# A change to a kernel

A Trainium2 kernel in raw Bass. Each change is traced through the code before it is run; then its result is given, and at the end why.

## The inputs

From the reference program:

~~~python
D_MODEL = 1024
BATCH = 1
SEQ = 2048
DEPTH = 1
CTX_LEN = 256
GRID_W = 64
D_INNER = 2 * D_MODEL
W_POOL = D_INNER // 2
W_SSD = D_INNER - W_POOL
POOL_WINDOWS = (2, 4, 8, 16)
N_POOL_GROUPS = len(POOL_WINDOWS)
POOL_GROUP_W = W_POOL // N_POOL_GROUPS
SSD_HEADDIM = 64
SSD_HEADS = W_SSD // SSD_HEADDIM
SSD_GROUPS = 4
SSD_HEADS_PER_GROUP = SSD_HEADS // SSD_GROUPS
D_STATE = 128
D_CONV = 4
CONV_LEFT = D_CONV // 2
CHUNK = 128
N_DIR = 2
GN = SSD_GROUPS * D_STATE
CONV_DIM = W_SSD + 2 * GN
OFF_POOL_Z = W_POOL
OFF_SSD_Z = 2 * W_POOL
OFF_XBC = 2 * W_POOL + W_SSD
OFF_DT = OFF_XBC + CONV_DIM
PROJ_DIM = OFF_DT + N_DIR * SSD_HEADS
EPS = 1e-6
_first_inputs = first_inputs
_narrow_inputs = first_inputs
CHUNK_2 = 64
D_MIX = D_MODEL
D_LRU = D_MIX // 2
D_ATTN = D_MIX - D_LRU
HEAD_DIM = 64
N_ATTN_HEADS = D_ATTN // HEAD_DIM
LRU_BLOCKS = 8
LRU_BLOCK_W = D_LRU // LRU_BLOCKS
CONV_W = 4
LRU_C = 8.0
Q_BLOCK = 128
N_IN = 2 * D_LRU + 4 * D_ATTN + N_ATTN_HEADS
def setup_inputs(seed=0):
    out = dict(first_inputs(seed))
    for name, value in second_inputs(seed + 1).items():
        if name != "x":
            out[name + "_2"] = value
    return out
def setup_inputs(seed=0):
    import zlib
    import numpy as np
    out = dict(_drawn_inputs(seed))
    spreads = {}
    factors = {'conv_b': 8.0, 'd_skip': 8.0, 'ssd_norm_w': 2.71, 'b_gate_a_2': 3.339}
    for name, (base, spread) in spreads.items():
        noise = np.random.default_rng([zlib.crc32(name.encode()), seed]).standard_normal(out[name].shape)
        drawn = base * np.exp(spread * noise) if base else spread * noise
        out[name] = __import__('jax').numpy.asarray(drawn.astype(out[name].dtype))
    for name, factor in factors.items():
        out[name] = (out[name] * factor).astype(out[name].dtype)
    return out
~~~

## The kernel

This version passes the check below. Parts that the changes do not touch are left out, as marked.

~~~python
from contextlib import ExitStack, contextmanager
import numpy as np
import concourse.bass as bass
from concourse import mybir
ALU = mybir.AluOpType
ACT = mybir.ActivationFunctionType
AX_X = mybir.AxisListType.X
F32 = mybir.dt.float32
F32R = mybir.dt.float32r
P = 128
D = 1024
KT = D // P
# ... lines 13 to 16 left out
CH = 512
NCH = SEQ // CH
EPS = 1e-6
W_HALF = 1024
HEADS, GROUPS, HPG, HD, NS = 16, 4, 4, 64, 128
# ... lines 22 to 44 left out
        before = self.base + self.local
# ... lines 46 to 51 left out
class Kit:
    def __init__(self, nc):
        self.nc, self.in_use = nc, []
    def sbuf(self, ctx, name, shape, dt=F32):
        return ctx.enter_context(self.nc.sbuf_tensor(name, shape, dt))
    def psum(self, ctx, name, shape):
        return ctx.enter_context(self.nc.psum_tensor(name, shape, F32))
# ... lines 59 to 71 left out
def softplus(v, step, exp, out, x, t):
    step(v.scalar_tensor_tensor(t[0], x, -1.0, x, ALU.mult, ALU.min))
    exp()
    step(v.tensor_scalar(t[1], t[0], 2.0, None, ALU.add))
# ... lines 76 to 79 left out
    for c in LOG1P_ODD[1:]:
        step(v.scalar_tensor_tensor(t[2], t[2], c, t[1], ALU.add, ALU.mult))
    step(v.scalar_tensor_tensor(t[2], t[2], 1.0, t[0], ALU.add, ALU.mult))
    step(v.tensor_scalar(t[0], x, 0.0, None, ALU.max))
    step(v.scalar_tensor_tensor(out, t[2], 2.0, t[0], ALU.mult, ALU.add))
# ... lines 85 to 88 left out
def front(nc, kit, a, s):
# ... lines 90 to 119 left out
    with ExitStack() as ctx:
# ... lines 121 to 156 left out
        S = k.sems("p1_", ("c_in", "silu_c", "mod_used", "mod", "square", "root", "xn", "turned_x", "full_a", "full_v",
                           "hi", "lo", "w_hi", "w_lo", "chunk", "read", "conv", "act", "pool", "pads", "turned", "group_read",
                           "tok_out", "act_out", "raw_out", "d_out", "inv_in", "half_used", "grow", "g_out", "b_in",
                           "mod2", "dt_in", "ask", "exp", "adt", "acum", "acum_read", "wst_ready", "r_turned", "r_hi", "r_lo",
                           "dec_out", "weighted", "summed", "state"))
# ... lines 162 to 164 left out
        x_in = [k.sem(f"p1_x_loaded{n}") for n in range(2)]
# ... lines 166 to 169 left out
        with nc.Block() as block:
            @block.sync
            def _(sp):
# ... lines 173 to 176 left out
                def load_x(t):
                    if t >= 2:
                        sp.wait_ge(S["xn"], t - 1)
                    sp.dma_start(xt[t % 2], a["x"][t * P:(t + 1) * P, :] if t < LT
                                 else a["ctx"][(t - LT) * P:(t - LT + 1) * P, :]).then_inc(x_in[t % 2], 16)
# ... lines 182 to 295 left out
            def _(act):
                def norm(t):
                    n = t % 2
                    act.wait_ge(x_in[n], 16 * (t // 2 + 1))
# ... lines 300 to 417 left out
            def _(v):
                def step(ins):
                    dve.mark(ins)
                    v.wait_ge(dve.sem, dve.value)
# ... lines 422 to 426 left out
                def affine(t):
# ... lines 428 to 431 left out
                    for q in range(4):
                        ins = v.tensor_scalar(tiles(full[n])[:, 4 + q, :], tiles(turn_bank(n)[1])[:, q, :], mA[:, which, 4 + q:5 + q],
                                              mS[:, which, 4 + q:5 + q], ALU.mult, ALU.add)
# ... lines 435 to 462 left out
                def conv(b):
# ... lines 464 to 468 left out
                    step(v.tensor_scalar(acc[:, 0:W], raw[:, 0:W], tap(0), s.cols1[:, V_CONVB + b:V_CONVB + b + 1],
                                         ALU.mult, ALU.add))
                    for q in range(1, 3):
                        step(v.scalar_tensor_tensor(acc[:, 0:W], raw[:, q:q + W], tap(q), acc[:, 0:W], ALU.mult, ALU.add))
                    v.scalar_tensor_tensor(acc[:, 0:W], raw[:, 3:3 + W], tap(3), acc[:, 0:W],
                                           ALU.mult, ALU.add).then_inc(S["conv"], 1)
                def pool(b):
# ... lines 476 to 484 left out
                    def spans(dst, src, n, cut):
# ... lines 486 to 488 left out
                        step(v.tensor_tensor(cut(dst, 8, n + 7), cut(src, 0, n - 1), cut(src, 1, n), ALU.add))
                        half = 2
                        while half < win:
                            step(v.tensor_tensor(cut(dst, 0, n + 8 - half), cut(dst, 0, n + 8 - half),
                                                 cut(dst, half, n + 8), ALU.add))
# ... lines 494 to 501 left out
                def gate_rows():
                    v.wait_ge(S["half_used"], 32)
                    v.wait_ge(S["b_in"], 16)
                    v.tensor_tensor(grow.rearrange("p (m c) -> p m c", c=CH), PS[0:3, 4:8, :],
                                    brow.rearrange("p (m c) -> p m c", c=CH), ALU.add).then_inc(S["grow"], 1)
                def shifts2():
                    v.wait_ge(S["half_used"], 16)
                    v.tensor_tensor(s.mod2[:, 0, :], psC2[:, 0:KT, 2], s.cols2[:, V2_BADA:V2_BADA + KT], ALU.add)
                    step(v.tensor_tensor(s.mod2[:, 1, :], psC2[:, KT:2 * KT, 2], s.cols2[:, V2_BADA + KT:V2_BADA + 2 * KT], ALU.add))
                    v.tensor_scalar(s.mod2[:, 1, :], s.mod2[:, 1, :], 1.0, None, ALU.add).then_inc(S["mod2"], 1)
# ... lines 512 to 514 left out
                def time_steps():
                    v.wait_ge(S["dt_in"], 64)
                    step(v.tensor_tensor(rows_of(xr), rows_of(xr), bias[:].unsqueeze(1).to_broadcast([P, TT, NDH]), ALU.add))
# ... lines 518 to 539 left out
                def advance(j):
# ... lines 541 to 551 left out
                    v.tensor_tensor(new.rearrange("p (b c) -> p b c", b=2), new.rearrange("p (b c) -> p b c", b=2), PS[:, 6:8, :],
                                    ALU.add).then_inc(S["state"], 1)
# ... lines 554 to 559 left out
                for w in range(2):
                    v.tensor_tensor(mS[:, w, :], psC[:, 0:KT, w], s.cols1[:, V_BADA:V_BADA + KT], ALU.add)
                    step(v.tensor_tensor(mA[:, w, :], psC[:, KT:2 * KT, w], s.cols1[:, V_BADA + KT:V_BADA + 2 * KT], ALU.add))
                    v.scalar_tensor_tensor(mA[:, w, :], mA[:, w, :], 1.0, s.cols1[:, V_NORM:V_NORM + KT],
                                           ALU.add, ALU.mult).then_inc(S["mod"], 1)
# ... lines 565 to 603 left out
            def _(pe):
# ... lines 605 to 609 left out
                def gate_cols(j):
# ... lines 611 to 614 left out
                    for q in range(KT):
                        mm = pe.matmul(PS[0:3, 4 + (m // 4 + 1) % 4, m % 4 * P:(m % 4 + 1) * P], sc3[:, q, :], wl[j % 3][:, q, :],
                                       start=(q == 0), stop=(q == KT - 1), skip_group_check=True)
                    mm.then_inc(S["half_used"], 1)
                def turn_x(t):
# ... lines 620 to 624 left out
                    for q in range(KT):
                        mm = pe.transpose(tiles(banks[q // 4])[:, q % 4, :], xn[t % 2][:, q * P:(q + 1) * P], s.ident[:])
# ... lines 627 to 637 left out
                def turn(b, gs):
                    src = act_b if b < DT or (b >= ZS and place(b) == "act") else raw
                    for g in gs:
# ... lines 641 to 651 left out
                        for q in range(4 if g < 4 else CT):
                            at = tile_cols(4 * g + q)
                            mm = pe.transpose(bank[:, q, :], src[:, at], s.ident[:])
                        mm.then_inc(S["turned"], 1)
                def state_sum(j):
# ... lines 657 to 659 left out
                    for g in range(GROUPS):
                        mm = pe.matmul(PS[:, 6 + g // 2, g % 2 * 256:(g % 2 + 1) * 256], st_b[j % 2][:, g * NS:(g + 1) * NS],
                                       st_x[j % 2][:, g * 256:(g + 1) * 256], start=True, stop=True, skip_group_check=True)
                    mm.then_inc(S["summed"], 1)
                def rows_turned():
                    pe.wait_ge(S["acum_read"], 2)
                    for q in range(4):
                        for j in range(4):
                            mm = pe.transpose(tiles(PS[0:NDH, 4 + q, :])[:, j, :], rows_of(acum)[:, 4 * q + j, :], s.ident[:])
# ... lines 669 to 732 left out
def ssd(nc, kit, a, s, w):
    NC = LT
    with ExitStack() as ctx:
        sb = lambda *args: kit.sbuf(ctx, *args)
        some = lambda name, count, shape: [sb(f"{name}{n}", shape) for n in range(count)]
        lndt, eac, wst, cdec = (sb("y_" + n, [P, LT, NDH]) for n in ("lndt", "eac", "wst", "cdec"))
        dskip = sb("y_dskip", [P, HEADS])
        hf, hb = some("y_hf", 2, [P, W_HALF]), some("y_hb", 2, [P, W_HALF])
        dec_f, dec_b = some("y_decay_f", 3, [P, HEADS, P]), sb("y_decay_b", [P, HEADS, P])
        xs, bt, zt = some("y_xs", 2, [P, W_HALF]), some("y_b", 2, [P, GROUPS * NS]), sb("y_z", [P, W_HALF])
        bT, cT = some("y_bT", 2, [P, GROUPS, P]), some("y_cT", 4, [P, GROUPS, P])
        seg_r, seg_l = sb("y_seg_r", [10, NDH * P], F32R), sb("y_seg_l", [10, 8, P], F32R)
        xw, xk, cb = sb("y_xw", [P, W_HALF]), sb("y_xskip", [P, W_HALF]), some("y_cb", 2, [P, GROUPS, P])
        y, tmp = some("y_out", 2, [P, W_HALF]), sb("y_tmp", [P, W_HALF])
        tri_r, ident_r = sb("y_masks_r", [P, 2, P], F32R), sb("y_ident", [P, P], F32R)
        piece = sb("y_w_piece", [P, D])
        psE = kit.psum(ctx, "psSeg", [P, 2, 4, P])
        psCB = psE[:, 1]
        psS, psY, psO = (kit.psum(ctx, n, [P, W_HALF]) for n in ("psSt", "psY", "psO"))
        k = kit
        S = k.sems("y_", ("cb", "cb_copied", "weighted", "summed", "state", "seg", "exp", "skip",
                          "merged", "decays", "inside", "off_f", "off_f_read", "forward", "off_b", "off_b_read", "summed_y",
                          "gated", "const", "rows_in", "masks_in", "const_in", "seg_in", "z_in", "w_in", "w_gated", "w_hi",
                          "w_lo"))
        bT_in, bt_in, x_in, h_in, y_out = ([k.sem(f"y_{what}{n}") for n in range(2)] for what in
                                           ("bT_loaded", "b_loaded", "xs_loaded", "hb_loaded", "stored"))
        cT_in = [k.sem(f"y_cT_loaded{n}") for n in range(4)]
        dve = Tally(k.sem("y_dve_chain"))
        tokens = lambda t, c: t[c * P:(c + 1) * P, :]
        cols = lambda t, c: t.rearrange("g n l -> n g l")[:, :, c * P:(c + 1) * P]
        part = lambda t, c, d: t[:, c, d * HEADS:(d + 1) * HEADS]
        with nc.Block() as block:
            @block.sync
            def _(sp):
                def load_bT(c):
                    sp.dma_start(bT[c % 2][:], cols(a["bT"], c)).then_inc(bT_in[c % 2], 16)
                def load_cT(c):
                    sp.dma_start(cT[c % 4][:], cols(a["cT"], c)).then_inc(cT_in[c % 4], 16)
                def load_bt(c):
                    sp.dma_start(bt[c % 2][:], tokens(a["b_tok"], c)).then_inc(bt_in[c % 2], 16)
                def load_xs(c):
                    sp.dma_start(xs[c % 2][:], tokens(a["xs_tok"], c)).then_inc(x_in[c % 2], 16)
                def load_hb(c):
                    sp.dma_start(hb[c % 2][:], a["h_bwd"][c]).then_inc(h_in[c % 2], 16)
                for n, mask in enumerate((a["causal_turned"], a["causal"])):
                    sp.dma_start(tmp[:, n * P:(n + 1) * P], mask).then_inc(S["masks_in"], 16)
                load_bT(0)
                load_cT(0)
                for n, t in enumerate((lndt, eac, wst, cdec)):
                    sp.dma_start(t[:].rearrange("p t h -> p (t h)"), a["ssd_rows"][n][:, 0:LT * NDH]).then_inc(S["rows_in"], 16)
                sp.dma_start(dskip[:], a["d_skip"].partition_broadcast(P)).then_inc(S["rows_in"], 16)
                sp.dma_start(hf[0][:], a["h_fwd"]).then_inc(S["rows_in"], 16)
                load_xs(0)
                load_bt(0)
                load_bT(1)
                load_cT(1)
                load_xs(1)
                load_bt(1)
                load_cT(2)
                for c in range(2):
                    load_hb(c)
                sp.dma_start(w.gate[:], a["gate_rows"][0:1, :].partition_broadcast(P)).then_inc(S["rows_in"], 16)
                sp.wait_ge(S["cb"], 1)
                load_bT(2)
                for c in range(NC):
                    if c + 3 < NC:
                        sp.wait_ge(S["cb"], c + 2)
                        load_bT(c + 3)
                        if c >= 1:
                            sp.wait_ge(S["off_b"], c)
                        load_cT(c + 3)
                    if c + 2 < NC - 1:
                        sp.wait_ge(S["summed"], c + 1)
                        load_bt(c + 2)
                    if c % 2 == 0:
                        if c >= 2:
                            sp.wait_ge(S["w_lo"], c // 2)
                        sp.dma_start(piece[:], a["w_out"][:, c // 2, :]).then_inc(S["w_in"], 16)
                    if c >= 1:
                        sp.wait_ge(S["gated"], c)
                        sp.dma_start(tokens(a["g_tok"], c - 1), y[(c - 1) % 2][:]).then_inc(y_out[(c - 1) % 2], 16)
# ... lines 814 to 819 stand in the diff
                        load_hb(c + 2)
                sp.wait_ge(S["gated"], NC)
                sp.dma_start(tokens(a["g_tok"], NC - 1), y[(NC - 1) % 2][:]).then_inc(y_out[(NC - 1) % 2], 16)
                for n in range(2):
                    sp.wait_ge(y_out[n], 16 * NC // 2)
            @block.gpsimd
            def _(g):
                def weighted(c):
                    g.wait_ge(x_in[c % 2], 16 * (c // 2 + 1))
                    if c >= 1:
                        g.wait_ge(S["summed"], c)
                    g.tensor_tensor(by_head(xw[:]), by_head(xs[c % 2][:]), heads_of(part(wst, c, 0)),
                                    ALU.mult).then_inc(S["weighted"], 1)
# ... lines 833 to 839 stand in the diff
                    g.wait_ge(S["z_in"], 16 * (c + 1))
                    g.tensor_tensor(y[c % 2][:], y[c % 2][:], zt[:], ALU.mult).then_inc(S["gated"], 1)
                def load_rows(c):
                    both = a["acum_rows"][:, c:c + 1]
                    g.dma_start(seg_r[0:2, :], both.rearrange("m o h l -> m (o h l)")).then_inc(S["seg_in"], 16)
                    for m in range(2):
                        g.dma_start(seg_l[2 + 4 * m:6 + 4 * m],
                                     both[m].rearrange("o (q j) l -> j (o q) l", j=4)).then_inc(S["seg_in"], 16)
                g.dma_start(seg_r[:], a["seg_r"]).then_inc(S["const_in"], 16)
                g.dma_start(seg_l[:], a["seg_l"]).then_inc(S["const_in"], 16)
                g.wait_ge(S["const_in"], 32)
                load_rows(0)
                g.wait_ge(S["rows_in"], 112)
                weighted(0)
                skip(0)
                g.wait_ge(S["seg"], 8)
                load_rows(1)
                g.wait_ge(S["seg"], 16)
                load_rows(2)
                for c in range(NC):
                    if c + 1 < NC - 1:
                        weighted(c + 1)
                    if c >= 1:
                        gated(c - 1)
                    if c % 2 == 1:
                        g.wait_ge(S["w_in"], 16 * (c // 2 + 1))
                        g.tensor_tensor(piece[:], piece[:], w.gate[:], ALU.mult).then_inc(S["w_gated"], 1)
                    if c + 1 < NC:
                        skip(c + 1)
                    if c + 3 < NC:
                        g.wait_ge(S["seg"], 8 * (c + 3))
                        load_rows(c + 3)
                gated(NC - 1)
            @block.scalar
            def _(act):
                def copied(c):
                    act.wait_ge(S["cb"], c + 1)
                    if c >= 2:
                        act.wait_ge(S["decays"], c - 1)
                    act.activation(cb[c % 2][:], psCB, ACT.Copy).then_inc(S["cb_copied"], 1)
                def exponentials(c):
                    for q in range(8):
                        act.wait_ge(S["seg"], 8 * c + q + 1)
                        if q == 0 and c >= 3:
                            act.wait_ge(S["inside"], c - 2)
                        if q == 4 and c >= 1:
                            act.wait_ge(S["merged"], c)
                        out = dec_f[c % 3] if q < 4 else dec_b
                        for j in range(4):
                            h = 4 * q + j
                            ins = act.activation(out[:, h % HEADS, :], psE[:, q % 2, j, :], ACT.Exp, bias=lndt[:, c, h:h + 1])
                        ins.then_inc(S["exp"], 1)
                act.wait_ge(S["rows_in"], 112)
                for c in range(2):
                    copied(c)
                    exponentials(c)
                for c in range(NC):
                    if c + 2 < NC:
                        copied(c + 2)
                        exponentials(c + 2)
                    if c % 2 == 1:
                        q = c // 2
                        act.wait_ge(S["w_gated"], q + 1)
                        act.activation(w.hi[:, q, :], piece[:], ACT.Copy,
                                       scale=s.cols1[:, V_PSCALE + q:V_PSCALE + q + 1]).then_inc(S["w_hi"], 1)
            @block.vector
            def _(v):
                def step(ins):
                    dve.mark(ins)
                    v.wait_ge(dve.sem, dve.value)
                def state(c):
                    if c >= 1:
                        v.wait_ge(S["summed_y"], c)
                    step(v.tensor_tensor(by_head(tmp[:]), by_head(hf[c % 2][:]), heads_of(part(cdec, c, 0)), ALU.mult))
                    v.wait_ge(S["summed"], c + 1)
                    if c >= 1:
                        v.wait_ge(S["off_f"], c)
                    v.tensor_tensor(hf[(c + 1) % 2][:], tmp[:], psS[:], ALU.add).then_inc(S["state"], 1)
                    v.wait_ge(S["state"], c + 1)
                def decays(c):
                    v.wait_ge(S["exp"], 8 * c + 8)
                    v.tensor_tensor(dec_f[c % 3][:], dec_f[c % 3][:], dec_b[:], ALU.add).then_inc(S["merged"], 1)
                    v.wait_ge(S["merged"], c + 1)
                    v.wait_ge(S["cb_copied"], c + 1)
                    m = dec_f[c % 3][:].rearrange("p (g q) l -> p g q l", g=GROUPS)
                    v.tensor_tensor(m, m, cb[c % 2][:].unsqueeze(2).to_broadcast([P, GROUPS, HPG, P]),
                                    ALU.mult).then_inc(S["decays"], 1)
                def forward(c):
                    v.wait_ge(S["off_f"], c + 1)
                    if c >= 2:
                        v.wait_ge(y_out[c % 2], 16 * (c // 2))
                    v.tensor_tensor(by_head(y[c % 2][:]), by_head(psO[:]), heads_of(part(eac, c, 0)),
                                    ALU.mult).then_inc(S["off_f_read"], 1)
                    v.wait_ge(S["off_f_read"], c + 1)
                    v.wait_ge(S["inside"], c + 1)
                    v.tensor_tensor(y[c % 2][:], y[c % 2][:], psY[:], ALU.add).then_inc(S["forward"], 1)
                def backward(c):
                    v.wait_ge(S["off_b"], c + 1)
                    v.tensor_tensor(by_head(tmp[:]), by_head(psO[:]), heads_of(part(eac, c, 1)),
# ... lines 939 to 945 stand in the diff
                v.wait_ge(S["const"], 2)
                decays(0)
                v.wait_ge(S["rows_in"], 112)
                for c in range(NC):
                    if c < NC - 1:
                        state(c)
                        decays(c + 1)
                    forward(c)
                    backward(c)
                    if c % 2 == 1:
                        q = c // 2
                        v.wait_ge(S["w_hi"], q + 1)
                        v.scalar_tensor_tensor(w.lo[:, q, :], piece[:], s.cols1[:, V_PSCALE + q:V_PSCALE + q + 1],
                                               w.hi[:, q, :].bitcast(F32), ALU.mult, ALU.subtract).then_inc(S["w_lo"], 1)
            @block.tensor
            def _(pe):
                def products(c):
                    pe.wait_ge(bT_in[c % 2], 16 * (c // 2 + 1))
                    pe.wait_ge(cT_in[c % 4], 16 * (c // 4 + 1))
                    if c >= 1:
                        pe.wait_ge(S["exp"], 8 * c)
                    for g in range(GROUPS):
                        mm = pe.matmul(psCB[:, g, :], bT[c % 2][:, g, :], cT[c % 4][:, g, :], start=True, stop=True)
                    mm.then_inc(S["cb"], 1)
                def exponents(c, q):
                    if q == 0:
                        pe.wait_ge(S["seg_in"], 48 * (c + 1))
                    if q == 1:
                        pe.wait_ge(S["cb_copied"], c + 1)
                    elif 8 * c + q >= 2:
                        pe.wait_ge(S["exp"], 8 * c + q - 1)
                    pe.matmul(psE[:, q % 2].rearrange("p h l -> p (h l)"), seg_l[:, q, :], seg_r[:, q * CH:(q + 1) * CH],
                              start=True, stop=False)
                    pe.matmul(psE[:, q % 2], ident_r[:], tri_r[:, q // 4].unsqueeze(1).to_broadcast([P, 4, P]), start=False,
                              stop=True).then_inc(S["seg"], 1)
                def sums(c):
                    pe.wait_ge(S["weighted"], c + 1)
                    pe.wait_ge(bt_in[c % 2], 16 * (c // 2 + 1))
                    if c >= 1:
                        pe.wait_ge(S["state"], c)
                    for g in range(GROUPS):
                        mm = pe.matmul(psS[:, g * 256:(g + 1) * 256], bt[c % 2][:, g * NS:(g + 1) * NS],
                                       xw[:, g * 256:(g + 1) * 256], start=True, stop=True)
                    mm.then_inc(S["summed"], 1)
                def offset(c, state):
                    for g in range(GROUPS):
# ... lines 992 to 1004 stand in the diff
                    products(c)
                    for q in range(8):
                        exponents(c, q)
                    if c == 0:
                        sums(0)
                pe.wait_ge(S["rows_in"], 112)
                for c in range(NC):
                    ahead = (lambda q: exponents(c + 2, q)) if c + 2 < NC else (lambda q: None)
                    if c + 2 < NC:
                        products(c + 2)
                    if c >= 1:
                        pe.wait_ge(S["state"], c)
# ... lines 1017 to 1033 stand in the diff
                    inside(c, range(10, 12))
                    ahead(5)
                    inside(c, range(12, 14))
                    ahead(6)
                    inside(c, range(14, 16)).then_inc(S["inside"], 1)
                    ahead(7)
                    pe.wait_ge(S["off_f_read"], c + 1)
                    pe.wait_ge(h_in[c % 2], 16 * (c // 2 + 1))
                    offset(c, hb[c % 2]).then_inc(S["off_b"], 1)
                    if c + 1 < NC - 1:
                        sums(c + 1)
def walk_tiles(eng, body, tally=None, per=0):
    body(0, 0)
    with eng.Fori(0, LT // 2 - 1) as i:
        if tally is None:
            for n in (1, 0):
                body(2 * i + 2 - n, n)
        else:
            with tally.turn(i, 2 * per, LT // 2 - 1):
                for n in (1, 0):
                    body(2 * i + 2 - n, n)
    body(LT - 1, 1)
def starts(t):
    return isinstance(t, int) and t == 0
def ends(t):
    return isinstance(t, int) and t == LT - 1
def rows_at(t, i):
    return t[i * P:(i + 1) * P, :] if isinstance(i, int) else t[bass.ds(i * P, P), :]
def cols_at(t, i):
    t = t.rearrange("k c n -> c k n")
    return t[:, :, i * P:(i + 1) * P] if isinstance(i, int) else t[:, :, bass.ds(i * P, P)]
def mix_out(nc, kit, a, s, w):
    MT = 2 * KT
    with ExitStack() as ctx:
        sb = lambda *args: kit.sbuf(ctx, *args)
        w_hi, w_lo = ([early[:, q, :] for q in range(EARLY)] + [late[:, q, :] for q in range(MT - EARLY)] for early, late in
                      ((w.hi, sb("wo_hi", [P, MT - EARLY, D], F32R)), (w.lo, sb("wo_lo", [P, MT - EARLY, D], F32R))))
        pw = sb("pool_w_sb", [P, 4, 2, 256])
        fnorm = sb("final_norm_row", [P, D])
        dt_, zp, g, xt = (sb(n, [P, D]) for n in ("m_d", "m_zp", "m_g", "m_x"))
        piece = (dt_, zp, g, xt)
        y_hi = [sb(f"m_y_hi{n}", [P, MT, P], F32R) for n in range(2)]
        y_lo = [sb(f"m_y_lo{n}", [P, MT, P], F32R) for n in range(2)]
        rt, hn = sb("m_res", [P, D]), sb("m_hn", [P, D])
        h2t = sb("m_h2", [P, D])
        junk = sb("m_junk", [P, D], mybir.dt.bfloat16)
        st4 = sb("m_group_stat", [P, 3, GROUPS])
        st1 = sb("m_stat", [P, 8])
        bn = sb("m_bn", [P, 2, 6])
        mv, spare = sb("m_meanvar", [P, 2]), sb("m_spare", [P, 1])
        psP, psG, psH = (kit.psum(ctx, n, [P, KT, P]) for n in ("psPool", "psG", "psH"))
        psM = kit.psum(ctx, "psMix", [P, 2, CH])
        tiles = lambda t: t[:].rearrange("p (k n) -> p k n", n=P)
        k = kit
        S = k.sems("m_", ("rows_in", "scaled", "w_hi_ok", "w_lo_ok", "ssq", "root4", "gs", "yp", "hi_p", "hi_g", "lo_p", "lo_g",
                  "pool", "turn_g", "turn_h", "half", "r", "sq", "root", "x1", "mv", "root2", "hn", "ev_a", "ev_v",
                  "d_in", "zp_in", "g_in", "x_in", "x1_out", "h2_out", "sum_ok"))
        p_in = [k.sem(f"m_piece_loaded{n}") for n in range(4)]
        dve = Tally(k.sem("m_dve_chain"))
        with nc.Block() as block:
            @block.sync
            def _(sp):
                for dst, src in ((fnorm[:], a["final_norm"].partition_broadcast(P)), (pw[:], a["pool_w"])):
                    sp.dma_start(dst, src).then_inc(S["rows_in"], 16)
                for q in range(EARLY, MT):
                    if q >= EARLY + 4:
                        sp.wait_ge(S["w_lo_ok"], q - EARLY - 3)
                    sp.dma_start(piece[q % 4][:], a["w_out"][:, q, :]).then_inc(p_in[q % 4], 16)
                sp.wait_ge(S["w_lo_ok"], MT - EARLY)
                def load(t):
                    if not starts(t):
                        sp.wait_ge(S["pool"], t)
                    sp.dma_start(tiles(dt_), cols_at(a["dT"], t)).then_inc(S["d_in"], 16)
                    if not starts(t):
                        sp.wait_ge(S["lo_p"], t)
                    sp.dma_start(tiles(zp), cols_at(a["zpT"], t)).then_inc(S["zp_in"], 16)
                    if not starts(t):
                        sp.wait_ge(S["turn_g"], t)
                    sp.dma_start(g[:], rows_at(a["g_tok"], t)).then_inc(S["g_in"], 16)
                load(0)
                sp.dma_start(xt[:], rows_at(a["x"], 0)).then_inc(S["x_in"], 16)
                load(1)
                def body(t, n):
# ... lines 1117 to 1119 left out
                    if not ends(t):
                        sp.dma_start(xt[:], rows_at(a["x"], t + 1)).then_inc(S["x_in"], 16)
# ... lines 1122 to 1190 left out
            def _(v):
                def step(ins):
                    dve.mark(ins)
                    v.wait_ge(dve.sem, dve.value)
# ... lines 1195 to 1224 left out
                def residual(t, q):
                    v.wait_ge(S["half"], 2 * t + q + 1)
                    if q == 0:
                        v.wait_ge(S["x_in"], 16 * (t + 1))
# ... lines 1229 to 1231 left out
                    v.tensor_tensor(rt[:, q * CH:(q + 1) * CH], psM[:, q, :], xt[:, q * CH:(q + 1) * CH],
                                    ALU.add).then_inc(S["r"], 1)
                def evacuate(t):
# ... lines 1235 to 1237 left out
                    for q in range(KT // 2, KT):
                        ins = v.tensor_scalar(tiles(h2t)[:, q, :], psH[:, q, :], s.mod2[:, 1, q:q + 1],
                                              s.mod2[:, 0, q:q + 1], ALU.mult, ALU.add)
                    ins.then_inc(S["ev_v"], 1)
                def body(t, n):
# ... lines 1243 to 1251 left out
                    v.tensor_tensor(st1[:, 2:3], st1[:, 0:1], st1[:, 1:2], ALU.add).then_inc(S["sum_ok"], 1)
# ... lines 1253 to 1274 left out
            def _(pe):
                def front(t, n):
# ... lines 1277 to 1287 left out
                    for q in range(KT):
                        mm = pe.transpose(psG[:, q, :], g[:, q * P:(q + 1) * P], s.ident[:])
                    mm.then_inc(S["turn_g"], 1)
                def turned_norm(t):
# ... lines 1292 to 1295 left out
                    for q in range(KT):
                        mm = pe.transpose(psH[:, q, :], hn[:, q * P:(q + 1) * P], s.ident[:])
# ... lines 1298 to 1321 left out
def projection2(nc, kit, a, s):
# ... lines 1323 to 1330 left out
    with ExitStack() as ctx:
# ... lines 1332 to 1357 left out
        S = k.sems("p2_", ("hi", "lo", "w_hi", "w_lo", "chunk", "read", "conv", "pads", "turned", "group_read", "tok_out",
                           "wg_zero", "wg_in", "seg_in", "fl_in", "ask", "exp", "halfc", "f_scan", "f_off", "f_parts", "f_out",
                           "z_in", "z_out", "gate", "sig", "ix", "tanh", "root", "h", "hz", "sq", "sum", "rms", "fl_out"))
        st_in = [k.sem(f"p2_h2_loaded{n}") for n in range(3)]
        w_in = [k.sem(f"p2_w_loaded{n}") for n in range(2)]
        x_in = [k.sem(f"p2_xc_loaded{n}") for n in range(2)]
# ... lines 1364 to 1374 left out
        with nc.Block() as block:
            @block.sync
            def _(sp):
# ... lines 1378 to 1403 left out
                def load_xc(u):
# ... lines 1405 to 1411 left out
                    sp.dma_start(xc[u % 2], a["xcT"][q][:, cols]).then_inc(x_in[u % 2], 16)
# ... lines 1413 to 1553 left out
            def _(v):
                def step(ins):
                    dve.mark(ins)
                    v.wait_ge(dve.sem, dve.value)
# ... lines 1558 to 1570 left out
                def conv(b):
# ... lines 1572 to 1578 left out
                    step(v.tensor_scalar(acc[:], shifted(0), tap(0), s.cols2[:, V2_CONVB + m:V2_CONVB + m + 1],
                                         ALU.mult, ALU.add))
                    for q in range(1, 3):
                        step(v.scalar_tensor_tensor(acc[:], shifted(q), tap(q), acc[:], ALU.mult, ALU.add))
                    v.scalar_tensor_tensor(acc[:], shifted(3), tap(3), acc[:], ALU.mult, ALU.add).then_inc(S["conv"], 1)
# ... lines 1584 to 1591 left out
                def decays(u):
                    v.wait_ge(S["root"], u + 1)
                    step(v.tensor_scalar(rr, rr, 1.0, None, ALU.add))
                    step(v.reciprocal(rr, rr))
                def scans(u):
                    step(v.scalar_tensor_tensor(rt, rt, 2.0, rr, ALU.mult, ALU.mult))
                    step(v.tensor_scalar(rr, rr, 2.0, -1.0, ALU.mult, ALU.add))
                    v.wait_ge(S["ix"], u + 1)
                    step(v.tensor_tensor(ii, ii, rt, ALU.mult))
                    v.tensor_tensor_scan(xc[u % 2], rr, ii, 0.0 if u % 2 == 0 else carry[:, 0:1],
                                         ALU.mult, ALU.add).then_inc(S["h"], 1)
# ... lines 1603 to 1612 left out
                def forget():
                    v.wait_ge(S["fl_in"], 16)
                    v.wait_ge(S["seg_in"], 32)
                    step(v.tensor_scalar(fx, fx, f_b[:], -1.0, ALU.add, ALU.mult))
                    softplus(v, step, ask, fs, fx, [f0, f1, f2])
                    step(v.memset(f0, 1.0))
                    step(v.tensor_tensor_scan(f1, f0, fs, 0.0, ALU.mult, ALU.add))
# ... lines 1620 to 1622 left out
                    step(v.tensor_scalar(f2, f1, f_off[:], 8.0, ALU.add, ALU.mult))
# ... lines 1624 to 1653 left out
            def _(pe):
                def turn(b, g):
# ... lines 1656 to 1663 left out
                    for q in range(4):
                        mm = pe.transpose(psT[:, g % 2, q, :], src[:, (4 * g + q) * P:(4 * g + q + 1) * P], s.ident[:])
                    mm.then_inc(S["turned"], 1)
                def gates(u, c):
# ... lines 1668 to 1671 left out
                    if c == 0:
                        pe.wait_ge(x_in[u % 2], 16 * (u // 2 + 1))
# ... lines 1674 to 1677 left out
                def sums(u):
                    pe.wait_ge(S["sq"], u + 1)
                    for t in range(8):
                        mm = pe.matmul(psQ[:, u % 2 * 8 + t, :], rt[:, t * P:(t + 1) * P], ones[:],
                                       start=(u == 0 and t == 0), stop=(u == NU - 1 and t == 7), skip_group_check=True)
# ... lines 1683 to 1707 left out
def attention(nc, kit, a, s, y, za):
# ... lines 1709 to 1718 left out
    with ExitStack() as ctx:
# ... lines 1720 to 1736 left out
        S = kit.sems("t_", ("tables_in", "ready", "raw_in", "act_split", "dve_split", "first", "first_read", "max",
                            "x_turned", "x_read", "logits", "prob", "pv", "out_read", "spare", "za_in"))
# ... lines 1739 to 1748 left out
        with nc.Block() as block:
# ... lines 1750 to 1768 left out
            def _(g):
# ... lines 1770 to 1774 left out
                def maxima(h, n, turns):
# ... lines 1776 to 1778 left out
                    g.tensor_tensor(spare[:], s.eps[:, 0:1], s.eps[:, 0:1], ALU.add).then_inc(S["spare"], 1)
# ... lines 1780 to 1791 left out
            def _(pe):
                def first_pass(h, i, n, cs):
                    for m in cs:
# ... lines 1795 to 1803 left out
                        mm = pe.matmul(psM[:, m % 2, 0:w], QB[n][0:KM_ROWS, j * P:(j + 1) * P],
                                       KM[n][:, c * CH:c * CH + w], start=True, stop=not edge, skip_group_check=True)
                        if edge:
                            mm = pe.matmul(psM[:, m % 2, w - P:w], ident_r[:], mask_q[:], start=False, stop=True,
                                           skip_group_check=True)
                        mm.then_inc(S["first"], 1)
                def logits(h, i, n, p):
# ... lines 1811 to 1815 left out
                    for e in range(2):
# ... lines 1817 to 1819 left out
                        pe.matmul(out, KA[n][:, ks], QA[n][:, qs], start=True, stop=False, skip_group_check=True)
                        mm = pe.matmul(out, KB[n][:, ks], QB[n][:, qs], start=False, stop=not edge, skip_group_check=True)
                        if edge:
                            mm = pe.matmul(psS[p % 2][:, e, off:off + (e + 1) * P], ident_r[:],
                                           mask_k[:, (1 - e) * P:2 * P], start=False, stop=True, skip_group_check=True)
                    mm.then_inc(S["logits"], 1)
                def values(h, n, p):
# ... lines 1827 to 1830 left out
                    for e in range(2):
                        o = max(off, (kt + e) * P - qc * CH)
                        mm = pe.matmul(psO[:, o:CH], va[n][:, kt + e, 0:VD], pt[p % 2][:, e, o:CH],
                                       start=(kt + e == 0), stop=(kt + e == 4 * qc + 3), skip_group_check=True)
                    mm.then_inc(S["pv"], 1)
                def turn_out(h, qc, k):
                    pe.wait_ge(S["out_read"], h * NCH + qc + 2)
                    pe.wait_ge(S["x_read"], h * TURNS + 1 + k)
                    for t in range(4):
                        mm = pe.transpose(turned_y[:, t, :], ot[:, t * P:(t + 1) * P], s.ident[0:VD, 0:VD])
                    mm.then_inc(S["x_turned"], 1)
                def turn_max(before):
# ... lines 1843 to 1845 left out
                    pe.transpose(psX[0:QT, 0:P], top[:], s.ident[:]).then_inc(S["x_turned"], 1)
# ... lines 1847 to 1897 left out
            def _(v):
                def step(ins):
                    dve.mark(ins)
                    v.wait_ge(dve.sem, dve.value)
# ... lines 1902 to 1964 left out
                v.tensor_copy(ident_r[:], s.ident[:])
# ... lines 1966 to 1981 left out
def out2(nc, kit, a, s, y, za):
    NT = W2 // P
    with ExitStack() as ctx:
# ... lines 1985 to 1999 left out
        S = kit.sems("o_", ("rows_in", "scaled", "w_hi", "w_lo", "za", "sq", "root", "ya", "turn", "hi_r",
                            "hi_a", "lo_r", "lo_a", "prod", "res", "mv", "root2", "norm", "y"))
        p_in = [kit.sem(f"o_piece_loaded{n}") for n in range(4)]
        hz_in, x_in, out = ([kit.sem(f"o_{m}{n}") for n in range(2)] for m in ("hz_loaded", "x_loaded", "stored"))
# ... lines 2004 to 2020 left out
        with nc.Block() as block:
            @block.sync
            def _(sp):
# ... lines 2024 to 2030 left out
                def load(t, n):
                    sp.dma_start(hz[n][:], cols_at(a["hzT"], t)).then_inc(hz_in[n], 16)
                    sp.dma_start(x[n][:], rows_at(a["x1"], t)).then_inc(x_in[n], 16)
# ... lines 2034 to 2045 left out
            def _(g):
                def body(t, i, n):
                    g.wait_ge(S["norm"], t + 1)
                    g.tensor_tensor(x[n][:], x[n][:], bias[:], ALU.add).then_inc(S["y"], 1)
# ... lines 2050 to 2080 left out
            def _(v):
                def step(ins):
                    dve.mark(ins)
                    v.wait_ge(dve.sem, dve.value)
# ... lines 2085 to 2110 left out
                def body(t, i, n):
# ... lines 2112 to 2115 left out
                    v.wait_ge(x_in[n], 16 * (i + 1))
                    v.wait_ge(S["prod"], 2 * (t + 1))
                    step(v.scalar_tensor_tensor(x[n][:], x[n][:], ALPHA, psA[:].rearrange("p h c -> p (h c)"),
                                                ALU.mult, ALU.add))
                    r1 = s.rstd_r[:, t:t + 1] if isinstance(t, int) else s.rstd_r[:, bass.ds(t, 1)]
                    v.scalar_tensor_tensor(x[n][:], psR[:].rearrange("p h c -> p (h c)"), r1, x[n][:], ALU.mult,
                                           ALU.add).then_inc(S["res"], 1)
# ... lines 2123 to 2143 left out
            def _(pe):
                def turn(t, n):
# ... lines 2146 to 2148 left out
                    for q in range(NT):
                        mm = pe.transpose(psG[n][:, q, :], ga[n][:, q * P:(q + 1) * P], s.ident[:])
# ... lines 2151 to 2169 left out
def packed(inputs):
# ... lines 2171 to 2195 left out
    return {
        "x": i["x"][0], "ctx": i["ctx"][0], "cols1": cols1, "cols2": cols2, "ident": np.eye(P, dtype=f),
# ... lines 2198 to 2223 left out
def tables(nc, kit, a, s):
    ok = kit.sem("tables_loaded")
    with nc.Block() as block:
        @block.sync
        def _(sp):
            for dst, src in ((s.cols1, a["cols1"]), (s.cols2, a["cols2"]), (s.ident, a["ident"])):
# ... lines 2230 to 2235 left out
def program(nc, a):
    kit, s = Kit(nc), Names()
    with ExitStack() as keep:
        s.cols1, s.cols2 = kit.sbuf(keep, "cols1", [P, P]), kit.sbuf(keep, "cols2", [P, 64])
        s.ident = kit.sbuf(keep, "ident", [P, P])
# ... lines 2241 to 2271 left out
~~~

## The check

Each version is built for the chip and then run in the instruction-level simulator with its race detector on. The run must end, and the outputs must be finite and agree with the reference within bounds. A version can fail by a data race, a semaphore race, a deadlock, NaN or inf, wrong values, a read of memory that it has not written, or a refusal by the build. The simulator fills memory that was never written with NaN and refuses most reads of bytes that still belong to an earlier tile. The race detector takes semaphore waits and drains, with what follows from them, as order. Queue order serves between TensorE's matmuls and transposes, except in the row-tile case below; on another engine it does not order a compute instruction's write after an earlier compute instruction's read, whatever the distance. It also counts as data races, when nothing orders them, two engines on one PSUM bank and 32-partition quadrant, reads included; two matmuls from different row tiles of one tiling mode into one bank and quadrant; and two Pool instructions in which different Q7 cores both read or both write the same 16 partitions, the cores being counted from each operand's start partition. A wait on an engine's compute instruction covers its earlier compute instructions. Most reads of SBUF or PSUM bytes last written under another tensor's name are refused, padding included.

## Change 1, to the kernel above

~~~diff
--- before.py
+++ after.py
@@ -814,6 +814,7 @@
                     sp.dma_start(zt[:], tokens(a["z_tok"], c)).then_inc(S["z_in"], 16)
                     if c + 2 < NC:
                         sp.wait_ge(S["inside"], c + 1)
+                        sp.wait_ge(S["skip"], c + 1)
                         load_xs(c + 2)
                     if c + 2 < NC:
                         sp.wait_ge(S["off_b"], c + 1)
@@ -833,7 +834,7 @@
                 def skip(c):
                     g.wait_ge(x_in[c % 2], 16 * (c // 2 + 1))
                     if c >= 1:
-                        g.wait_ge(S["inside"], c)
+                        g.wait_ge(S["summed_y"], c)
                     g.tensor_tensor(by_head(xk[:]), by_head(xs[c % 2][:]), heads_of(dskip[:]), ALU.mult).then_inc(S["skip"], 1)
                 def gated(c):
                     g.wait_ge(S["summed_y"], c + 1)
@@ -939,7 +940,9 @@
                                     ALU.mult).then_inc(S["off_b_read"], 1)
                     v.wait_ge(S["off_b_read"], c + 1)
                     v.wait_ge(S["forward"], c + 1)
-                    v.tensor_tensor(y[c % 2][:], y[c % 2][:], tmp[:], ALU.add).then_inc(S["summed_y"], 1)
+                    step(v.tensor_tensor(y[c % 2][:], y[c % 2][:], tmp[:], ALU.add))
+                    v.wait_ge(S["skip"], c + 1)
+                    v.tensor_tensor(y[c % 2][:], y[c % 2][:], xk[:], ALU.add).then_inc(S["summed_y"], 1)
                 v.wait_ge(S["masks_in"], 32)
                 v.tensor_copy(tri_r[:], tmp[:, 0:2 * P].rearrange("p (d l) -> p d l", l=P)).then_inc(S["const"], 1)
                 v.tensor_copy(ident_r[:], s.ident[:]).then_inc(S["const"], 1)
@@ -992,13 +995,10 @@
                         mm = pe.matmul(psO[:, g * 256:(g + 1) * 256], cT[c % 4][:, g, :], state[:, g * 256:(g + 1) * 256],
                                        start=True, stop=True)
                     return mm
-                def skipped(q):
-                    pe.matmul(psY[:, q * CH:(q + 1) * CH], s.ident[:], xk[:, q * CH:(q + 1) * CH],
-                              start=True, stop=False, skip_group_check=True)
                 def inside(c, heads):
                     for h in heads:
                         mm = pe.matmul(psY[:, h * HD:(h + 1) * HD], dec_f[c % 3][:, h, :], xs[c % 2][:, h * HD:(h + 1) * HD],
-                                       start=False, stop=h % 8 == 7, skip_group_check=True)
+                                       start=True, stop=True, skip_group_check=True)
                     return mm
                 pe.wait_ge(S["const"], 2)
                 for c in range(2):
@@ -1017,17 +1017,14 @@
                         pe.wait_ge(S["off_b_read"], c)
                     offset(c, hf[c % 2]).then_inc(S["off_f"], 1)
                     pe.wait_ge(S["decays"], c + 1)
-                    pe.wait_ge(S["skip"], c + 1)
                     if c >= 1:
                         pe.wait_ge(S["forward"], c)
-                    skipped(0)
                     inside(c, range(0, 4))
                     ahead(0)
                     inside(c, range(4, 6))
                     ahead(1)
                     inside(c, range(6, 8))
                     ahead(2)
-                    skipped(1)
                     ahead(3)
                     inside(c, range(8, 10))
                     ahead(4)
~~~

### Trace

**Step 1. The hunks in order.**
- Sync: adds `sp.wait_ge(S["skip"], c + 1)` before `load_xs(c + 2)`. Touches `xs[c % 2]`, semaphore `skip`.
- Pool `skip(c)`: its guard changes from `S["inside"] >= c` to `S["summed_y"] >= c`. Touches `xk`, `xs`.
- Vector `backward(c)`: the sum with `tmp` becomes a `step`, then a wait on `skip >= c + 1` and a new add of `xk` into `y`, which now carries `summed_y`.
- Tensor: `skipped` is deleted; `inside` changes to `start=True, stop=True` for each head. Touches `psY`, 64 columns per head, 8 heads per bank.
- Tensor main loop: `pe.wait_ge(S["skip"], c + 1)` and both `skipped` calls go.

**Step 2. Sync hunk.** `load_xs(c + 2)` overwrites `xs[c % 2]`, whose readers are `weighted(c)` and `skip(c)` on Pool and `inside(c)` on TensorE. The `inside` wait covers TensorE. The new `skip >= c + 1` covers `skip(c)`, and `weighted(c)` comes earlier on Pool (before the loop for c=0, iteration c-1 otherwise), so the same wait covers it. For c=0 the wait is skip >= 1, met by the prelude's `skip(0)`. For c=13 (NC = 16, as 2048 tokens in tiles of 128) it is skip >= 14. The overwrite is guarded.

**Step 3. Pool hunk: xk's lifetime.** `skip(c)` writes the single buffer `xk`. Its only reader is now the new Vector add of chunk c-1, which increments `summed_y` to c. The guard `g.wait_ge(S["summed_y"], c)` therefore closes the write after read. The first write, c=0, has no earlier reader. The Vector read of `xk` waits for `skip >= c + 1`, that is `skip(c)`, and `skip(c + 1)` cannot start until that read has finished.

**Step 4. Does the new coupling of Pool and Vector close a cycle?** Pool iteration 0: `weighted(1)` needs `summed >= 1` from `sums(0)` in the prelude. `skip(1)` needs `summed_y >= 1`, from `backward(0)`, which needs `skip >= 1` (prelude) and `off_b >= 1` (TensorE iteration 0). TensorE iteration 0 needs `seg_in` 48·3 for `exponents(2, ·)`; `load_rows(2)` is issued in Pool's prelude. So chunk 0 ends and `skip(1)` runs.

Middle trip c=5: `skip(6)` waits for `summed_y >= 6`, chunk 5. `load_rows(8)` follows it and is needed by `exponents(8, ·)` in TensorE iteration 6, after `off_b` of chunk 5. `sums(6)`, at the end of TensorE iteration 5, needs `weighted(6)`, which stands before `skip(6)` in Pool iteration 5. At odd c, `w_gated` also stands before `skip(c + 1)`, and its `w_in` came in sync iteration c-1. That load's `w_lo` wait is for an earlier Vector iteration. Sync at c=5 waits for `skip >= 6`, which is `skip(5)`, in Pool iteration 4. Every wait points backwards; no cycle appears. At c=15 there is no `skip(16)`.

**Step 5. Vector hunk.** The first add into `y[c % 2]` is closed by `step`'s wait on the chain semaphore; the second add then reads it safely. `xk` and `y` are SBUF [128, 1024] fp32, legal operands, both starting at partition 0. `summed_y` now rises on the later add, so `gated(c)`, which waits for `summed_y >= c + 1`, sees the finished sum. `state(c)`, which rewrites `tmp` after `summed_y >= c`, is covered too, since the add that reads `tmp` comes earlier. The store's reuse of `y` is still guarded by `y_out` in `forward`.

**Step 6. start=True for each head.** Eight heads share a 2 KiB bank. Does a later head's start damage an earlier head's result? The Trainium skill's page "PSUM — Partial Sum Buffer" says that the first matmul of a group clears bits over the bank and the quadrants written, not data. Each head here is a complete group of one matmul, never accumulated again, so its 64 columns stay. All 1024 columns are written on each trip. `psY`'s earlier reader is `forward(c - 1)`, and `pe.wait_ge(S["forward"], c)` stays. The values in `psY + xk` equal the old accumulated sum up to rounding.

**Step 7. What went with the removed `skip` wait on TensorE?** Two things rested on it: the read of `xk`, now gone, and possibly the arrival of `xs`. `inside(c)` still reads `xs[c % 2][:, h * HD:(h + 1) * HD]`. No printed TensorE line waits on `x_in`. The old `skip >= c + 1` implied it, because `skip(c)` first does `g.wait_ge(x_in[c % 2], 16 * (c // 2 + 1))`. Is there another carrier of that order?

`sums(c)` waits for `S["weighted"] >= c + 1`, and `weighted(c)` also waits on that `x_in` level. Chunk 0: `sums(0)` runs in the prelude, before `inside(0)`. Chunk 1: `sums(1)` runs at the end of iteration 0, before `inside(1)`. Chunk 7: `sums(7)` at the end of iteration 6. These are covered.

**Step 8. The last chunk.** The call is `if c + 1 < NC - 1: sums(c + 1)`. At c=13 it runs `sums(14)`; at c=14 the test is 15 < 15, false. So `sums(15)` never runs, and Pool likewise skips `weighted(15)` by `if c + 1 < NC - 1`. `weighted` therefore says nothing about chunk 15.

`load_xs(15)` is issued in sync iteration 13 into `xs[1]`, raising `x_in[1]` to 128. The only wait at 128 is in `skip(15)`, Pool iteration 14. What Pool signals after it is `skip`=16, then in iteration 15 `gated(14)` and `w_gated`, and after the loop `gated(15)`.

TensorE's waits before `inside(15)` are `state >= 15`, `off_b_read >= 15`, `decays >= 16` and `forward >= 15`. These come from `state(14)`, the first operation of `backward(14)`, `decays(15)` and `forward(14)`. `backward(14)` waits for only `skip >= 15`, that is `skip(14)`, and even that after its `off_b_read`. `skip(14)` waits on `x_in[0]`, the other slot. ScalarE's contributions to `decays(15)` wait on `seg`, `cb`, `inside` and `merged`, none downstream of `skip(15)`.

**Step 9. Could a DMA order itself carry it?** `load_hb(15)` is issued after `load_xs(15)` on the same queue, but its `h_in` wait stands after `inside` in iteration 15. The Trainium skill's DMA page also says completion is not FIFO per issuing engine, and that only the full count shows that the data landed. Sync's own waits on `inside` and `skip` order the issue of the load after older reads, not its landing before the new one. The `xs[1]` write of chunk 15 and TensorE's read of it in `inside(15)` are unordered.

**Step 10. Weighing.** The load starts about two chunks ahead, so the bytes have probably landed when `inside(15)` reads them, and values would then come out right. The detector counts order, however, and the missing order does not depend on timing. No deadlock, build refusal or PSUM fault was found. The forecast is a data race on `xs[1]` between the DMA of chunk 15 and the TensorE read, certain on every schedule.

Verdict before the run: it fails with a data race (chance of passing: 6 in 100).

### Result

The version failed with a data race.

~~~text
RaceCondition: Single-core race (core 0)
READ(y_xs1) without proper synchronization with prior op WRITE(y_xs1) that updates y_xs_loaded1 to 128, but this READ only waited on y_xs_loaded1 >= 112 since its last clear or decrement (64 increments before that are not counted). The prior op is SDMA packets on HWDGE queue of SP (qSPDynamicHW) engines 0,1,2,3,4,5,6,7,8,9,10,11,12,13,14,15 (#322 on engine 0).
Prior Instruction I-8602 :  SP DMACopy wait:S[y_skip]>=14 out=[dt.float32@y_xs1_set:[[1024, 128], [1, 1024]]] in=[dt.float32@scratch_xs_tok_set+1966080:[[1024, 128], [1, 1024]]] queue=qSPDynamicHW mode=Copy oob_is_err=True cce_op=AluOpType.bypass single_packet=False ant_dge_precooked=True  update:S[y_xs_loaded1]+=16
Current Instruction I-11075 :  PE Matmult wait:S[y_forward]>=15 out=[dt.float32@psY_set:[[1024, 128], [1, 64]]] in=[dt.float32@y_xs1_set:[[1024, 128], [1, 64]], dt.float32@y_decay_f0_set:[[2048, 128], [1, 128]]] start_tensor_calc=True stop_tensor_calc=True tile_size=(128, 128) tile_position=(0, 0) 
~~~

## Trying a fix

Step 8 found this fault: the read of `y_xs1` is `inside(15)`, which waits for 128 on `y_xs_loaded1` nowhere, only 112 through `weighted(13)`. The removed TensorE `skip` wait set it off. TensorE needs its own arrival wait, which restores no tie to `xk`.

~~~diff
--- before.py
+++ after.py
@@ -1020,4 +1020,5 @@
                     if c >= 1:
                         pe.wait_ge(S["forward"], c)
+                    pe.wait_ge(x_in[c % 2], 16 * (c // 2 + 1))
                     inside(c, range(0, 4))
                     ahead(0)
~~~

For chunk 15 the new wait asks `x_in[1]` for 16 * 8 = 128, the full count of its load. The next load into a slot waits for `inside >= c + 1`, so its increments come after this wait. A new deadlock is the risk, but `load_xs(c)` is issued two sync iterations earlier and needs only older chunks. The remaining doubt is a second fault around `psY` or `xk`; both have printed guards, so a pass is likely. Chance of passing: 94 in 100.

The patched version passed the check.

The pass confirms that the direct wait closes the race and brings no deadlock; the patched version was not run on a chip. It cures the fault, keeps the whole change and gives up nothing, since the read needs those bytes. "`load_xs(c)` is issued two sync iterations earlier" is false for chunks 0 and 1: `load_xs(0)` and `load_xs(1)` stand before the sync loop.

## Why change 1 failed

The deciding rule comes from the DMA page of the Trainium skill: only the full increment of the completion semaphore shows that data has landed. In the passing kernel TensorE got that order through `skip(c)`, which waits for the load before it signals, and for the last chunk it had no second carrier. A chip would be exposed too: should the load be late, `inside(15)` could read chunk 13's stale data.

The trace in hindsight. Right cause. Step 8 decided it, with the loop bound that drops `weighted(15)` and `sums(15)`.

Step 7's "No printed TensorE line waits on `x_in`" is too wide: `gates` in `projection2` has `pe.wait_ge(x_in[u % 2], 16 * (u // 2 + 1))`, on another phase's semaphore; within `ssd` it holds. Step 8's "wait on `seg`, `cb`, `inside` and `merged`" is incomplete: `copied` also waits on `decays` (>= 14 for chunk 15), and ScalarE's loop on `w_gated`. Neither list touches the finding.

The patched version's pass settles, for the simulator, steps 4 and 6: no deadlock, and `start=True` per head is sound.

To carry over. When a change removes a wait together with the operand it served, list what else that wait carried, such as a DMA's arrival, and check the first and last trips, where a loop bound may drop the other instruction that carried it.
